# A change to a kernel

A Trainium2 kernel in Tile. Each change is traced through the code before it is run; then its result is given, and at the end why.

## The inputs

From the reference program:

~~~python
D_MODEL = 1024
BATCH = 1
SEQ = 512
DEPTH = 1
GRID_W = 64
N_Q_HEADS = 16
N_KV_HEADS = 4
HEAD_DIM = 64
ROPE_THETA = 10000.0
Q_BLOCK = 128
SSD_EXPAND = 2
D_INNER = SSD_EXPAND * D_MODEL
SSD_HEAD_DIM = 64
N_SSD_HEADS = D_INNER // SSD_HEAD_DIM
N_SSD_GROUPS = 4
D_STATE = 128
D_CONV = 5
CHUNK = 128
D_FF = 4 * D_MODEL
EPS = 1e-6
ATTN_Q_DIM = N_Q_HEADS * HEAD_DIM
ATTN_KV_DIM = N_KV_HEADS * HEAD_DIM
CONV_DIM = D_INNER + 2 * N_SSD_GROUPS * D_STATE
D_IN_PROJ = ATTN_Q_DIM + 2 * ATTN_KV_DIM + CONV_DIM + D_INNER + 2 * N_SSD_HEADS + 2 * D_MODEL
DEPTH_2 = 2
N_A = max(1, DEPTH_2 // 2)
N_B = DEPTH_2 - N_A
D_RNN = 1280
RNN_BLOCKS = 10
RNN_BW = D_RNN // RNN_BLOCKS
CONV_WIDTH = 4
LRU_C = 8.0
N_HEADS = 8
QK_NOPE = 128
QK_ROPE = 64
V_DIM = 128
KV_RANK = 256
Q_RANK = 384
ATTN_SCALE = (QK_NOPE + QK_ROPE) ** -0.5
_drawn_inputs = setup_inputs
def setup_inputs(seed=0):
    out = dict(first_inputs(seed))
    for name, value in second_inputs(seed + 1).items():
        if name != "x":
            out[name + "_2"] = value
    return out
def setup_inputs(seed=0):
    import zlib
    import numpy as np
    out = dict(_drawn_inputs(seed))
    spreads = {}
    factors = {'norm1_w': 8.0,
     'norm2_w': 5.822,
     'q_norm_w': 8.0,
     'k_norm_w': 8.0,
     'conv_b': 8.0,
     'ssd_D': 8.0,
     'ssd_norm_w': 8.0,
     'norm_a_2': 4.027,
     'b_rg_2': 8.0,
     'b_ig_2': 8.0,
     'norm_kv_2': 8.0,
     'kv_norm_2': 8.0,
     'norm_b_2': 8.0,
     'q_norm_2': 8.0,
     'final_norm_2': 2.839}
    for name, (base, spread) in spreads.items():
        noise = np.random.default_rng([zlib.crc32(name.encode()), seed]).standard_normal(out[name].shape)
        drawn = base * np.exp(spread * noise) if base else spread * noise
        out[name] = __import__('jax').numpy.asarray(drawn.astype(out[name].dtype))
    for name, factor in factors.items():
        out[name] = (out[name] * factor).astype(out[name].dtype)
    return out
~~~

## The kernel

This version passes the check below. Parts that the changes do not touch are left out, as marked.

~~~python
from contextlib import ExitStack, contextmanager
import concourse.bass as bass
import concourse.tile as tile
from concourse import mybir
F32 = mybir.dt.float32
F32R = mybir.dt.float32r
AF = mybir.ActivationFunctionType
ALU = mybir.AluOpType
AX = mybir.AxisListType
PSUM = bass.MemoryType.PSUM
T = 512
NT = 4
EPS = 1e-6
SCALE_B = (128 + 64) ** -0.5
NEG = -1.0e30
FIRST = [4, 5, 0, 1]
NSSD = 18
NF = 14
NATT = 11
NMLP = 34
NRG = 34
NMLA = 40
NW = 4
MODA = [1, 4]
ATT = ["qg q q qg q q q q".split(), "q qg q q qg q q q".split(), "q qg q q qg q q q".split(), "g - - g - - g -".split()]
Q0 = 2
CORE = "S0 S1 M0 S2 S3 M1 S4 S5 M2 M3 Y0 M4 M5 Y1 M6 M7 Y2 Y3"
NC = 18
LO = {"start": 4, "ssd": 4, "attn": 4, "merge": 4, "mlp": 4, "rglru": 4, "mla_in": 4, "mla": 4}
ENG = {"ew": "gpsimd", "ssq": "gpsimd", "st": "gpsimd", "yo": "gpsimd", "sq": "gpsimd", "res": "gpsimd", "norm": "gpsimd",
       "norm2": "gpsimd", "a2": "gpsimd", "accS": "gpsimd", "hsplit": "gpsimd"}
FB = [32, 0]
def r32(ap):
    return ap.bitcast(F32)
class Build:
    def __init__(self, tc, ctx, a, out, dbg=None):
        self.tc, self.nc, self.a, self.out, self.dbg = tc, tc.nc, a, out, dbg or {}
        enter = ctx.enter_context
        self.mm = enter(tc.tile_pool(name="mm", bufs=4, space=PSUM))
        self.px = enter(tc.tile_pool(name="px", bufs=4, space=PSUM))
        self.n = 0
        self.stack = []
        self.lo_n = 0
        self.lo_pool = 4
        self.tag = "t"
    @contextmanager
    def phase(self, nt=0, nbig=0, side="left", nw=0, nf=0):
        i = self.nm("p")
        with ExitStack() as st:
            def pool(n, bufs):
                return st.enter_context(self.tc.tile_pool(name=n + i, bufs=bufs, side=side, reuse_waits="tile"))
            p = {"sm": pool("sm", 2), "c": pool("c", 1)}
            if nt:
                p["t"] = pool("t", nt)
            if nf:
                p["f"] = pool("f", nf)
            if nbig:
                p["big"] = pool("big", nbig)
            if nw:
                p["wr"], p["wh"], p["wl"] = [pool(x, nw) for x in ("wr", "wh", "wl")]
            self.stack.append(p)
            yield
            self.stack.remove(p)
    def e(self, k):
        return getattr(self.nc, ENG[k])
    @contextmanager
    def fills(self):
        self.tag = "f"
        yield
        self.tag = "t"
    def pool(self, k):
        return next(p[k] for p in reversed(self.stack) if k in p)
    def nm(self, s):
        self.n += 1
        return f"{s}{self.n}"
    def c(self, shape, name, dt=F32, pool=None):
        return (pool or self.pool("c")).tile(shape, dt, name=name, tag=name)
    def t(self, name="t", dt=F32, shape=(128, 512)):
        return self.pool(self.tag).tile(list(shape), dt, tag="t", name=self.nm(name))
    def big(self, name, dt=F32):
        return self.pool("big").tile([128, 8, 512], dt, tag="big", name=self.nm(name))
    def ps(self, shape=(128, 512), name="px"):
        return self.px.tile(list(shape), F32, tag="px", name=self.nm(name))
    def pm(self, shape=(128, 512), name="pm"):
        return self.mm.tile(list(shape), F32, tag="mm", name=self.nm(name))
    def small(self, shape, tag, dt=F32, bufs=2):
        return self.pool("sm").tile(list(shape), dt, tag=tag, name=self.nm(tag), bufs=bufs)
    def dump(self, name, ap):
        if name in self.dbg:
            self.nc.sync.dma_start(out=self.dbg[name], in_=ap)
    def weight(self, ap):
# ... lines 92 to 95 left out
        raw = self.pool("wr").tile([128, 1024], F32, tag="wr", name=self.nm("wr"))
        hi = self.pool("wh").tile([128, 1024], F32R, tag="wh", name=self.nm("wh"))
        lo = self.pool("wl").tile([128, 1024], F32R, tag="wl", name=self.nm("wl"))
        v = [x[:, :n].rearrange("p (k m) -> p k m", k=ap.shape[1]) for x in (raw, hi, lo)]
        nc.sync.dma_start(out=v[0], in_=ap)
        nc.scalar.copy(out=hi[:, :n], in_=raw[:, :n])
        self.lo_n += 1
        eng = nc.gpsimd if (self.lo_n * self.lo_pool) % 12 < self.lo_pool else nc.vector
        eng.tensor_tensor(out=lo[:, :n], in0=raw[:, :n], in1=r32(hi[:, :n]), op=ALU.subtract)
        return v[1], v[2]
    def split(self, hi, lo, src, eng=None):
        self.nc.scalar.copy(out=hi, in_=src)
        (eng or self.nc.vector).tensor_tensor(out=lo, in0=src, in1=r32(hi), op=ALU.subtract)
    def mm3(self, out, lh, ll, rh, rl, start, stop):
        m = self.nc.tensor.matmul
        m(out, lhsT=lh, rhs=rh, start=start, stop=False)
        m(out, lhsT=lh, rhs=rl, start=False, stop=False)
        m(out, lhsT=ll, rhs=rh, start=False, stop=stop)
    def gemm_cm(self, blocks, rhs, evac, halves=0, kouter=0):
        m = 0
        while m < len(blocks):
            n = min(halves or kouter, len(blocks)) if m == 0 and (halves or kouter) else 1
            pss = [self.pm() for _ in range(n)]
            ws = []
            for i in range(n):
                w = []
                for ap in blocks[m + i]:
                    wh, wl = self.weight(ap)
                    w += [(wh[:, kk], wl[:, kk]) for kk in range(ap.shape[1])]
                ws.append(w)
            kt = len(ws[0])
            cuts = [(0, 256), (256, 512)] if n > 1 and halves else [(0, 512)]
            ks = [[k] for k in range(kt)] if n > 1 and kouter else [range(kt)]
            for c0, c1 in cuts:
                for kr in ks:
                    for i in range(n):
                        for k in kr:
                            rh, rl = rhs(k)
                            self.mm3(pss[i][:, c0:c1], ws[i][k][0], ws[i][k][1], rh[:, c0:c1], rl[:, c0:c1],
                                     k == 0, k == kt - 1)
            for i in range(n):
                evac(m + i, pss[i])
            m += n
    def gemm_tm(self, blocks, lhs, evac, n, touter=False):
        for b, blk in enumerate(blocks):
            hold = touter and b == len(blocks) - 1
            pss = [self.pm() for _ in range(NT)]
            tot = sum(ap.shape[1] for ap in blk)
            ks = []
            for ap in blk:
                ws = self.weight(ap)
                ks.append([(len(ks), ws, kk) for kk in range(ap.shape[1])])
            k0 = [sum(ap.shape[1] for ap in blk[:i]) for i in range(len(blk))]
            order = [(t, i) for t in range(NT) for i in range(len(blk))] if hold else \
                [(t, i) for i in range(len(blk)) for t in range(NT)]
            for t, i in order:
                for _, (wh, wl), kk in ks[i]:
                    k = k0[i] + kk
                    lh, ll = lhs(k)
                    s = slice(t * 128, t * 128 + 128)
                    self.mm3(pss[t][:, :n], lh[:, s], ll[:, s], wh[:, kk], wl[:, kk], k == 0, k == tot - 1)
                if i == len(blk) - 1:
                    evac(b, t, pss[t][:, :n])
    def rstd(self, ss, d, tag, out=None):
        g = self.nc.gpsimd
        r = self.small(list(ss.shape), tag) if out is None else out
        g.tensor_scalar(out=r, in0=ss, scalar1=1.0 / d, scalar2=EPS, op0=ALU.mult, op1=ALU.add)
        g.tensor_tensor(out=r, in0=r, in1=self.mhalf.to_broadcast(list(ss.shape)) if len(ss.shape) == 2 else
                        self.mhalf.unsqueeze(2).to_broadcast(list(ss.shape)), op=ALU.pow)
        return r
    def setup(self):
        nc, a = self.nc, self.a
        self.eps = self.c([128, 1], "eps")
        nc.vector.memset(self.eps, EPS)
        self.mhalf = self.c([128, 1], "mhalf")
        nc.vector.memset(self.mhalf, -0.5)
        self.ident = self.c([128, 128], "ident")
        nc.sync.dma_start(out=self.ident, in_=a["k_ident"])
    def load(self, name, shape, src=None, eng=None, pool=None):
        x = self.c(shape, name + "_s", pool=pool)
        (eng or self.nc.sync).dma_start(out=x, in_=self.a[name] if src is None else src)
        return x
    def mod_tiles(self, js):
        nc = self.nc
        for j in js:
            w = self.pool("wr").tile([128, 1024], F32, tag="wr", name=self.nm("wada"))
            nc.sync.dma_start(out=w, in_=self.a["w_ada"][j])
            nc.vector.scalar_tensor_tensor(out=w, in0=w, scalar=1.0, in1=self.cs, op0=ALU.mult,
                                           op1=ALU.mult, accum_out=self.modc[:, j:j + 1])
# ... lines 185 to 214 left out
    def stats(self, name):
        return [self.stack[0]["c"].tile([128, NT], F32, name=f"{name}{i}", tag=f"{name}{i}") for i in range(3)]
# ... lines 217 to 231 left out
    def mod_setup(self):
        self.modc = self.c([128, 48], "modc")
        self.bada = self.load("b_ada", [128, 48])
        self.n1 = self.load("norm1_w", [128, 8])
        self.n2 = self.load("norm2_w", [128, 8])
    def silu_c(self):
        nc, a = self.nc, self.a
        c, th = [self.pool("wr").tile([128, 1024], F32, tag="wr", name=self.nm("c"))[0:1] for _ in range(2)]
# ... lines 240 to 248 left out
    def mod_cols(self, j0, n):
        s = slice(j0, j0 + n)
        self.nc.vector.tensor_tensor(out=self.modc[:, s], in0=self.modc[:, s], in1=self.bada[:, s], op=ALU.add)
# ... lines 252 to 291 left out
    def h(self, k):
        return self.hh[:, k], self.hl[:, k]
# ... lines 294 to 322 left out
        def evac(m, ps):
            x = self.t("dtx")
            nc.scalar.copy(out=x[0:64], in_=ps[0:64])
            p = self.ps((128, 4, 64))
            for c in range(4):
                nc.tensor.transpose(out=p[:, c], in_=x[0:64, c * 128:c * 128 + 128], identity=self.ident[0:64, 0:64])
            dr = self.t("dtr", shape=(128, 4, 64))
            nc.vector.tensor_tensor(out=dr, in0=p, in1=self.dtb.unsqueeze(1).to_broadcast([128, 4, 64]), op=ALU.add)
            dt = tk1[:, :, 64:128]
            self.softplus(dt, dr, [self.t("sp", shape=(128, 4, 64)) for _ in range(3)])
            av = self.t("av", shape=(128, 4, 64))
            nc.vector.scalar_tensor_tensor(out=av, in0=dt, scalar=-1.0,
                                           in1=self.aexp.unsqueeze(1).to_broadcast([128, 4, 64]), op0=ALU.mult,
                                           op1=ALU.mult)
            p = self.ps((128, 4, 64))
            nc.tensor.matmul(p[:, :, 0:32], lhsT=self.tri[:, 0], rhs=av[:, :, 0:32], start=True, stop=True)
            nc.tensor.matmul(p[:, :, 32:64], lhsT=self.strict, rhs=av[:, :, 32:64], start=True, stop=True)
            tot = self.ps((128, 4, 64))
            nc.tensor.matmul(tot, lhsT=self.ones, rhs=av, start=True, stop=True)
            cs = tk1[:, :, 0:64]
            nc.scalar.copy(out=cs, in_=p)
            st = self.t("cst", F32R, (128, 4, 128))
            self.split(st[:, :, 0:64], st[:, :, 64:128], cs)
            p = self.ps()
            for c in range(4):
                nc.tensor.transpose(out=p[:, c * 128:c * 128 + 128], in_=r32(st[:, c]), identity=self.ident)
            nc.scalar.copy(out=self.csb, in_=p)
            nc.scalar.activation(out=self.dcy, in_=tot, func=AF.Exp)
            nc.vector.tensor_tensor(out=tk2[:, :, 0:32], in0=tot[:, :, 0:32], in1=cs[:, :, 0:32], op=ALU.subtract)
            nc.vector.tensor_copy(out=tk2[:, :, 32:96].rearrange("p c (d h) -> p c d h", d=2),
                                  in_=cs.rearrange("p c (d h) -> p c d h", d=2)[:, :, ::-1])
            nc.vector.tensor_tensor(out=tk2[:, :, 96:128], in0=tot[:, :, 32:64], in1=cs[:, :, 32:64],
                                    op=ALU.subtract)
            nc.scalar.activation(out=tk2, in_=tk2, func=AF.Exp)
            nc.vector.tensor_tensor(out=tk2[:, :, 0:64], in0=tk2[:, :, 0:64], in1=dt, op=ALU.mult)
        wh, wl = self.weight(a["w_dt"][0])
# ... lines 359 to 363 left out
    def taps(self, ps, w, b, offs):
        nc = self.nc
        acc = self.t("acc")
        c = offs.index(0)
        nc.scalar.activation(out=acc, in_=ps, func=AF.Identity, scale=w[:, c:c + 1], bias=b)
        for j, o in enumerate(offs):
            if o:
                lo, hi = max(0, -o), min(T, T - o)
                nc.vector.scalar_tensor_tensor(out=acc[:, lo:hi], in0=ps[:, lo + o:hi + o], scalar=w[:, j:j + 1],
                                               in1=acc[:, lo:hi], op0=ALU.mult, op1=ALU.add)
        return acc
    def conv(self, m, ps):
        nc = self.nc
        acc = self.taps(ps, self.convw[:, m], self.convb[:, m:m + 1], [-2, -1, 0, 1, 2])
        th = self.t("th")
        nc.scalar.activation(out=th, in_=acc, func=AF.Tanh)
        nc.vector.scalar_tensor_tensor(out=th, in0=th, scalar=1.0, in1=acc, op0=ALU.add, op1=ALU.mult)
        return th
    def xbc(self, g, i):
        m = g * 4 + i if i < 4 else 16 + g + 4 * (i - 4)
        def evac(_, ps):
            self.xb[g][i] = self.conv(m, ps)
        self.gemm_cm([[self.a["w_xbc"][m]]], self.h, evac)
    def z(self, g, j):
        nc = self.nc
        def evac(m, ps):
            th = self.t("zt")
            nc.scalar.activation(out=th, in_=ps, func=AF.Tanh, scale=0.5)
            nc.vector.scalar_tensor_tensor(out=th, in0=th, scalar=1.0, in1=ps, op0=ALU.add, op1=ALU.mult)
            self.zt[g, j] = th
        self.gemm_cm([[self.a["w_z"][g * 4 + j]]], self.h, evac)
    def ssd_out(self, g, mp):
        nc = self.nc
        wh, wl = self.weight(self.a["w_ssd_out"][g * 4 + mp])
# ... lines 398 to 407 left out
    def ssd_core(self, g):
        nc = self.nc
        xsT, BT, CT = self.xb[g][:4], self.xb[g][4], self.xb[g][5]
        xtm = self.pool("sm").tile([128, 4, 512], F32, tag="xtm", name=self.nm("xtm"), bufs=1)
# ... lines 412 to 431 left out
        yoff = self.pool("sm").tile([128, 4, 512], F32, tag="yoff", name=self.nm("yoff"), bufs=1)
        def hb(ap):
            return ap.unsqueeze(2).to_broadcast([128, 8, 64])
        def v8(ap):
            return ap.rearrange("p (h d) -> p h d", h=8)
# ... lines 437 to 516 left out
    def ssd(self, first):
# ... lines 518 to 529 left out
        self.qk = {}
# ... lines 531 to 553 left out
        for mp in range(4):
# ... lines 555 to 557 left out
            self.ssd_out(3, mp)
        with self.fills():
            for _ in q0:
                pass
        R = self.R = self.c([128, 512], "R", pool=self.stack[-2]["c"])
        p = self.ps()
        nc.tensor.matmul(p, lhsT=self.ones, rhs=self.ssacc, start=True, stop=True)
        nc.scalar.activation(out=R, in_=p, func=AF.Sqrt, scale=1.0 / 2048, bias=self.eps)
        nc.vector.reciprocal(out=R, in_=R)
    def gate_ssd(self, m):
        nc, acc = self.nc, self.accS
        gt = []
        self.gate_tile(8 + m, gt)
        self.e("accS").tensor_tensor(out=acc[:, m], in0=acc[:, m], in1=self.R, op=ALU.mult)
        nc.vector.scalar_tensor_tensor(out=acc[:, m], in0=gt[0], scalar=1.0, in1=acc[:, m], op0=ALU.add, op1=ALU.mult)
    def gate_tile(self, m, out, t=None):
        th = (t or self.t)("gt")
        self.gemm_cm([[self.a["w_gate"][m]]], self.h,
                     lambda i, ps: self.nc.scalar.activation(out=th, in_=ps, func=AF.Tanh, scale=0.5))
        out.append(th)
    def softmax_tile(self, p, n, half=False):
        nc = self.nc
        nmax = self.small([128, 1], "nmax", bufs=4)
        nc.vector.tensor_reduce(out=nmax, in_=p, axis=AX.X, op=ALU.max, negate=True)
        e = self.t("pr")
        s = self.small([128, 1], "psum", bufs=4)
        nc.scalar.activation(out=e[:, :n], in_=p, func=AF.Exp, bias=nmax, accum_out=s)
        nc.vector.reciprocal(out=s, in_=s)
        if half:
            self.e("norm2").tensor_scalar(out=e[:, :n], in0=e[:, :n], scalar1=s, scalar2=0.5, op0=ALU.mult, op1=ALU.mult)
        else:
            self.e("norm").tensor_scalar(out=e[:, :n], in0=e[:, :n], scalar1=s, scalar2=1.0, op0=ALU.mult, op1=ALU.mult)
        return e
    def attn_tables(self, pool):
# ... lines 592 to 595 left out
        for nme in ("q", "k"):
            w = self.c([128, 2, 64], nme + "nw")
            nc.sync.dma_start(out=w, in_=a[nme + "_norm_w"].unsqueeze(0).to_broadcast([128, 2, 64]))
            A = self.c([128, 4, 64], nme + "A", pool=pool)
            B = self.c([128, 4, 64], nme + "B", pool=pool)
# ... lines 601 to 605 left out
    def qkv(self, g):
        nc, a = self.nc, self.a
        qkv = self.pool("sm").tile([128, 4, 384], F32, tag="qkv", name=self.nm("qkv"), bufs=1)
        self.gemm_tm([[a["w_qkv"][g, i] for i in range(4)]], self.h,
                     lambda b, t, ps: nc.scalar.copy(out=qkv[:, t], in_=ps), 384)
        yield
        ss = self.small([128, 4, 5], "ss5")
        for t in range(NT):
            sq = self.small([128, 320], "sq", bufs=1)
            nc.scalar.activation(out=sq, in_=qkv[:, t, 0:320], func=AF.Square)
            nc.vector.tensor_reduce(out=ss[:, t], in_=sq.rearrange("p (h d) -> p h d", h=5), axis=AX.X, op=ALU.add)
        rs = self.rstd(ss, 64, "rs5")
        vv = self.t("v", F32R, (128, 4, 128))
        self.split(vv[:, :, 0:64], vv[:, :, 64:128], qkv[:, :, 320:384])
        for t in range(NT):
            xq = qkv[:, t, 0:320].rearrange("p (h d) -> p h d", h=5)
            nc.vector.tensor_tensor(out=xq, in0=xq, in1=rs[:, t].unsqueeze(2).to_broadcast([128, 5, 64]),
                                    op=ALU.mult)
        yield
        def stack(st):
            p = self.ps()
            for t in range(NT):
                nc.tensor.transpose(out=p[:, t * 128:t * 128 + 128], in_=r32(st[:, t]), identity=self.ident)
            q = self.t("stk", F32R)
            nc.scalar.copy(out=q, in_=p)
            return q
        stk, kst = [], []
        for h in (4, 0, 1, 2, 3):
            A, B = self.tab["k" if h == 4 else "q"]
            m1 = self.small([128, 4, 64], "m1", bufs=2)
            m2 = self.small([128, 4, 64], "m2", bufs=2)
            x = qkv[:, :, h * 64:h * 64 + 64]
            x5 = x.rearrange("p t (f r e) -> p t f r e", f=2, r=2)
            B5 = B.rearrange("p t (f r e) -> p t f r e", f=2, r=2)
            o5 = m2.rearrange("p t (f r e) -> p t f r e", f=2, r=2)
            nc.vector.tensor_tensor(out=m1, in0=x, in1=A, op=ALU.mult)
            for r in range(2):
                nc.vector.tensor_tensor(out=o5[:, :, :, r], in0=x5[:, :, :, 1 - r], in1=B5[:, :, :, r], op=ALU.mult)
            nc.vector.tensor_tensor(out=m1, in0=m1, in1=m2, op=ALU.add)
            st = self.t("st", F32R, (128, 4, 128))
            if h < 4:
                self.split(st[:, :, 0:64], st[:, :, 64:128], m1)
                stk.append(stack(st))
            else:
                sl = self.t("st", F32R, (128, 4, 128))
                self.split(st[:, :, 0:64], sl[:, :, 0:64], m1)
                for x in (st, sl):
                    nc.scalar.copy(out=x[:, :, 64:128], in_=r32(x[:, :, 0:64]))
                    kst.append(stack(x))
            yield
        self.qk[g] = (stk, kst, vv)
    def heads(self, g):
        nc = self.nc
        stk, (kh, kl), vv = self.qk.pop(g)
        def scores(h):
            pr = []
            for t in range(NT):
                p = self.ps()
                s = slice(t * 128, t * 128 + 128)
                nc.tensor.matmul(p, lhsT=stk[h][:, s], rhs=kh, start=True, stop=False)
                nc.tensor.matmul(p, lhsT=stk[h][:, s], rhs=kl, start=False, stop=True)
                pr.append(self.softmax_tile(p, 512))
            return pr
        nxt = scores(0)
        yield
        for h in range(4):
            pr = nxt
            if h < 3:
                nxt = scores(h + 1)
                yield
            po = self.ps()
            for kt in range(4):
                p = self.ps()
                for t in range(NT):
                    nc.tensor.transpose(out=p[:, t * 128:t * 128 + 128], in_=pr[t][:, kt * 128:kt * 128 + 128],
                                        identity=self.ident)
                ph, pl = self.t("ph", F32R), self.t("pl", F32R)
                self.split(ph, pl, p)
                nc.tensor.matmul(po, lhsT=vv[:, kt], rhs=ph, start=kt == 0, stop=False)
                nc.tensor.matmul(po, lhsT=vv[:, kt], rhs=pl, start=False, stop=kt == 3)
            if h % 2 == 0:
                of = self.t("of")
            d = slice(64 * (h % 2), 64 * (h % 2) + 64)
            e = slice(64 * (1 - h % 2), 64 * (1 - h % 2) + 64)
            nc.scalar.copy(out=of[d], in_=po[e])
            nc.vector.tensor_tensor(out=of[d], in0=of[d], in1=po[d], op=ALU.add)
            if h % 2 == 1:
                m = g * 2 + h // 2
                self.split(self.oh[:, m], self.ol[:, m], of)
            yield
    def attention(self):
        jobs = [lambda m=m: self.gate_ssd(m) for m in range(8)]
        for g in range(4):
            nxt = self.qkv(g + 1) if g < 3 else iter(())
            for k, _ in enumerate(self.heads(g)):
                with self.fills():
                    if k in MODA:
                        self.mod_tiles([32 + g * 2 + MODA.index(k)])
                    for x in ATT[g][k]:
                        if x == "q":
                            next(nxt, None)
                        elif x == "g" and jobs:
                            jobs.pop(0)()
            with self.fills():
                for _ in nxt:
                    pass
        for f in jobs:
            f()
    def merge(self):
        nc, a = self.nc, self.a
        oh, ol, acc, mh, ml = self.oh, self.ol, self.accS, self.mh, self.ml
        for m in range(8):
            gt = []
            self.gate_tile(m, gt)
            th = gt[0]
            def evac(i, ps):
                nc.vector.scalar_tensor_tensor(out=th, in0=th, scalar=1.0, in1=ps, op0=ALU.add, op1=ALU.mult)
                nc.vector.tensor_tensor(out=th, in0=th, in1=acc[:, m], op=ALU.add)
                self.split(mh[:, m], ml[:, m], th)
            self.gemm_cm([[a["w_attn_out"][m]]], lambda k: (oh[:, k], ol[:, k]), evac)
            self.mod_tiles([40 + m])
    def gate_rows(self, j, s):
        nc, a = self.nc, self.a
        g = self.gb[j]
        if True:
            for half in range(2):
                p = self.ps()
                for k in range(4):
                    nc.tensor.matmul(p[:, k * 128:k * 128 + 128],
                                     lhsT=self.modc[:, j + half * 4 + k:j + half * 4 + k + 1].to_broadcast([128, 128]),
                                     rhs=self.ident, start=True, stop=True)
                nc.scalar.activation(out=g[:, half * 512:half * 512 + 512], in_=p, func=AF.Copy, scale=s)
    def residual_setup(self):
        nc, a = self.nc, self.a
        xb = self.big("x")
        xv = xb.rearrange("p a b -> p (a b)").rearrange("p (t d) -> p t d", t=NT)
        for t in range(NT):
            nc.sync.dma_start(out=xv[:, t], in_=a["x"][t])
        self.xv = xv
    def resid(self, gate, b, t, ps, st=None):
        nc = self.nc
        x = self.xv[:, t, b * 512:b * 512 + 512]
        if gate is not None:
            tmp = self.t("rt")
            nc.vector.tensor_tensor(out=tmp, in0=ps, in1=gate[:, b * 512:b * 512 + 512], op=ALU.mult)
            (nc.vector if st else self.e("res")).tensor_tensor(out=x, in0=x, in1=tmp, op=ALU.add)
        else:
            nc.vector.tensor_tensor(out=x, in0=x, in1=ps, op=ALU.add)
        if st:
            self.half_stats(st, x, b, t)
    def out_proj(self):
        a, mh, ml = self.a, self.mh, self.ml
        self.r2 = self.stats("r2")
        self.gemm_tm([[a["w_o"][b, i] for i in range(4)] for b in range(2)], lambda k: (mh[:, k], ml[:, k]),
                     lambda b, t, ps: self.resid(self.gb[16], b, t, ps, self.r2), 512, touter=True)
        self.dump("x1", self.xv)
    def mlp(self):
        nc, a, xv = self.nc, self.a, self.xv
        self.r3 = self.stats("r3")
        g2 = self.c([128, 8], "g2")
        nc.vector.scalar_tensor_tensor(out=g2, in0=self.modc[:, 32:40], scalar=1.0, in1=self.n2,
                                       op0=ALU.add, op1=ALU.mult)
        hh, hl = self.big("h2", F32R), self.big("h2", F32R)
        self.transpose_norm(lambda t: xv[:, t], self.r2, [(g2, self.modc[:, 24:32], hh, hl)])
        for ch in range(4):
            rt = []
            def evac(m, ps):
                r = self.t("r")
                nc.scalar.activation(out=r, in_=ps, func=AF.Relu)
                self.e("sq").tensor_tensor(out=r, in0=r, in1=r, op=ALU.mult)
                hi, lo = self.t("rh", F32R), self.t("rl", F32R)
                self.split(hi, lo, r)
                rt.append((hi, lo))
            self.gemm_cm([[a["w_mlp1"][ch * 8 + m]] for m in range(8)], lambda k: (hh[:, k], hl[:, k]), evac,
                         halves=4 if ch == 0 else 0)
            self.gemm_tm([[a["w_mlp2"][ch, b, i] for i in range(4)] for b in range(2)], lambda k: rt[k],
                         lambda b, t, ps: self.resid(self.gb[40], b, t, ps, self.r3 if ch == 3 else None), 512,
                         touter=ch == 3)
        self.dump("x2", xv)
    def rglru(self):
        nc, a = self.nc, self.a
        xv = self.xv
        self.r4 = self.stats("r4")
        na = self.load("norm_a", [128, 8])
        hh, hl = self.big("ha", F32R), self.big("ha", F32R)
        self.transpose_norm(lambda t: xv[:, t], self.r3, [(na, None, hh, hl)])
# ... lines 792 to 796 left out
        for b in (br, bi):
            nc.vector.tensor_scalar(out=b, in0=b, scalar1=0.5, scalar2=None, op0=ALU.mult)
        sp = self.c([128, 10], "sp")
        nc.vector.tensor_scalar(out=lam, in0=lam, scalar1=-1.0, scalar2=None, op0=ALU.mult)
        self.softplus(sp, lam, [self.small([128, 10], "spt", bufs=3) for _ in range(3)])
        spp = self.c([128, 10], "spp")
        spn = self.c([128, 10], "spn")
        nc.vector.tensor_scalar(out=spp, in0=sp, scalar1=4.0, scalar2=None, op0=ALU.mult)
        nc.vector.tensor_scalar(out=spn, in0=sp, scalar1=-4.0, scalar2=None, op0=ALU.mult)
        rhs = lambda k: (hh[:, k], hl[:, k])
        yT = []
        xbs, sgs = {}, {}
        def xin(i, ps):
            xbs[i] = self.taps(ps, cw[:, i], cb[:, i:i + 1], [-3, -2, -1, 0])
        def gin(i, ps):
            sgs[i] = s = self.t("sg")
            nc.scalar.activation(out=s, in_=ps, func=AF.Tanh, scale=0.5)
            nc.vector.scalar_tensor_tensor(out=s, in0=s, scalar=1.0, in1=ps, op0=ALU.add, op1=ALU.mult)
        def product(jobs, halves=0):
            self.gemm_cm([[a["w_in_a"][i + 10 * (f is gin)]] for f, i in jobs], rhs,
                         lambda m, ps: jobs[m][0](jobs[m][1], ps), halves=halves)
        product([(xin, 0), (xin, 1), (gin, 0), (gin, 1)], halves=4)
        for i0 in range(0, 10, 5):
            av, vv, ib = [], [], []
            v5 = self.pool("sm").tile([128, 5, 512], F32, tag="v5", name=self.nm("v5"), bufs=1)
            for i in range(i0, i0 + 5):
                col = lambda x: x[:, i:i + 1]
                if i >= 2:
                    product([(xin, i)])
                xb = xbs.pop(i)
                wg = self.small([128, 2, 128], "wg")
                nc.sync.dma_start(out=wg, in_=a["w_gates"][i])
                pr, pi = self.ps(), self.ps()
                nc.tensor.matmul(pr, lhsT=wg[:, 0], rhs=xb, start=True, stop=True)
                nc.tensor.matmul(pi, lhsT=wg[:, 1], rhs=xb, start=True, stop=True)
                th, ti, ty = self.t("thr"), self.t("thi"), self.t("ty")
                nc.scalar.activation(out=th, in_=pr, func=AF.Tanh, scale=0.5, bias=col(br))
                nc.scalar.activation(out=ti, in_=pi, func=AF.Tanh, scale=0.5, bias=col(bi))
                nc.scalar.activation(out=ty, in_=th, func=AF.Tanh, scale=col(spp), bias=col(spp))
                nc.scalar.activation(out=th, in_=th, func=AF.Exp, scale=col(spn), bias=col(spn))
                nc.vector.scalar_tensor_tensor(out=ti, in0=ti, scalar=1.0, in1=xb, op0=ALU.add, op1=ALU.mult)
                self.e("a2").tensor_tensor(out=xb, in0=th, in1=th, op=ALU.mult)
                nc.vector.scalar_tensor_tensor(out=v5[:, i - i0], in0=xb, scalar=1.0, in1=ty, op0=ALU.add, op1=ALU.mult)
                av.append(th)
                vv.append(v5[:, i - i0])
                ib.append(ti)
                if i >= 2:
                    product([(gin, i)])
            nc.scalar.activation(out=v5, in_=v5, func=AF.Sqrt, scale=1.0 / 16.0)
            for j in range(5):
                nc.vector.tensor_tensor(out=vv[j], in0=vv[j], in1=ib[j], op=ALU.mult)
                nc.vector.tensor_tensor_scan(out=vv[j], data0=av[j], data1=vv[j], initial=0.0, op0=ALU.mult, op1=ALU.add)
                nc.vector.tensor_tensor(out=vv[j], in0=vv[j], in1=sgs.pop(i0 + j), op=ALU.mult)
                hi, lo = self.t("yh", F32R), self.t("yl", F32R)
                self.split(hi, lo, vv[j])
                yT.append((hi, lo))
        self.gemm_tm([[a["w_out_a"][b, i] for i in range(5)] for b in range(2)], lambda k: yT[k],
                     lambda b, t, ps: self.resid(None, b, t, ps, self.r4), 512, touter=True)
        self.dump("x3", self.xv)
    def rope(self, dst_hi, dst_lo, src, cos, sin, nh):
        nc = self.nc
        cb = cos.unsqueeze(1).to_broadcast([128, nh, 32])
        sb = sin.unsqueeze(1).to_broadcast([128, nh, 32])
        m1 = self.t("rp", shape=(128, nh, 64))
        m2 = self.t("rp", shape=(128, nh, 64))
        x1, x2 = src[:, :, 0:32], src[:, :, 32:64]
        nc.vector.tensor_tensor(out=m1[:, :, 0:32], in0=x1, in1=cb, op=ALU.mult)
        nc.vector.tensor_tensor(out=m1[:, :, 32:64], in0=x2, in1=cb, op=ALU.mult)
        nc.vector.tensor_tensor(out=m2[:, :, 0:32], in0=x2, in1=sb, op=ALU.mult)
        nc.vector.tensor_tensor(out=m2[:, :, 32:64], in0=x1, in1=sb, op=ALU.mult)
        nc.vector.tensor_tensor(out=m1[:, :, 0:32], in0=m1[:, :, 0:32], in1=m2[:, :, 0:32], op=ALU.subtract)
        nc.vector.tensor_tensor(out=m1[:, :, 32:64], in0=m1[:, :, 32:64], in1=m2[:, :, 32:64], op=ALU.add)
        self.split(dst_hi, dst_lo, m1)
    def mla_in(self):
        nc, a = self.nc, self.a
        xv = self.xv
        keep = self.stack[-2]["t"]
        def kt(name):
            return keep.tile([128, 512], F32R, tag="t", name=self.nm(name))
        nkv = self.load("norm_kv", [128, 8])
        nb = self.load("norm_b", [128, 8])
        kvn = self.load("kv_norm", [128, 2])
        qn = self.load("q_norm", [128, 3])
        cos = self.load("k_cos2", [128, 4, 32])
        sin = self.load("k_sin2", [128, 4, 32])
        kh, kl = self.big("hk", F32R), self.big("hk", F32R)
        bh, bl = self.big("hb", F32R), self.big("hb", F32R)
        self.transpose_norm(lambda t: xv[:, t], self.r4,
                            [(nkv, None, kh, kl), (nb, None, bh, bl)])
        ck = self.c([128, 4, 320], "ck")
        self.gemm_tm([[a["w_dkv"][i] for i in range(4)]], lambda k: (kh[:, k], kl[:, k]),
                     lambda b, t, ps: nc.scalar.copy(out=ck[:, t], in_=ps), 320)
        cq = self.c([128, 4, 384], "cq")
        self.gemm_tm([[a["w_dq"][i] for i in range(4)]], lambda k: (bh[:, k], bl[:, k]),
                     lambda b, t, ps: nc.scalar.copy(out=cq[:, t], in_=ps), 384)
        def low_norm(src, d, gam, nme):
# ... lines 893 to 901 left out
            for k in range(d // 128):
# ... lines 903 to 907 left out
                nc.scalar.activation(out=f, in_=p, func=AF.Identity, scale=gam[:, k:k + 1])
                hi, lo = kt(nme), kt(nme)
                self.split(hi, lo, f)
                res.append((hi, lo))
            return res
        krs = [self.t("krs", F32R, (128, 4, 128)) for _ in range(2)]
        for t in range(NT):
            hi, lo = [x[:, t, 0:64].unsqueeze(1) for x in krs]
            self.rope(hi, lo, ck[:, t, 256:320].unsqueeze(1), cos[:, t], sin[:, t], 1)
        self.kr = []
        for x in krs:
# ... lines 919 to 926 left out
        self.cqT = low_norm(cq, 384, qn, "cqT")
        self.sgs = []
        def gevac(m, ps):
            sg = keep.tile([128, 512], F32, tag="t", name=self.nm("sg"))
            nc.scalar.activation(out=sg, in_=ps, func=AF.Tanh, scale=0.5)
            nc.vector.scalar_tensor_tensor(out=sg, in0=sg, scalar=1.0, in1=ps, op0=ALU.add, op1=ALU.mult)
            self.sgs.append(sg)
        self.gemm_cm([[a["w_gb"][h]] for h in range(8)], lambda k: (bh[:, k], bl[:, k]), gevac)
    def mla(self):
        nc, a, xv, ckT, cqT, kr = self.nc, self.a, self.xv, self.ckT, self.cqT, self.kr
        cosq = self.load("k_cos2", [128, 4, 32])
# ... lines 938 to 944 left out
        def qevac(b, t, ps):
            st = [self.t("qrst", F32R, (128, 4, 128)) for _ in range(2)]
            for i in range(2):
                self.rope(st[i][:, :, 0:64], st[i][:, :, 64:128],
                          ps[:, i * 256:i * 256 + 256].rearrange("p (h d) -> p h d", h=4), cosq[:, t], sinq[:, t], 4)
            qrt.append(st)
# ... lines 951 to 961 left out
        def values(i):
            vt = vts[i] = []
            def vevac(b, t, ps):
                v = self.t("v", F32R, (128, 2, 256))
                self.split(v[:, 0], v[:, 1], ps)
                vt.append(v)
            self.gemm_tm([[a["w_uv"][i]]], lambda k: ckT[k], vevac, 256)
        def prep(h):
            kn = [self.t("kn", F32R), self.t("kn", F32R)]
            self.gemm_cm([[a["w_uk"][h]]], lambda k: ckT[k], lambda m, ps: self.split(kn[0], kn[1], ps))
            qp = [self.t("qp", F32R), self.t("qp", F32R)]
            def qs(m, ps):
                nc.scalar.activation(out=qp[0], in_=ps, func=AF.Identity, scale=SCALE_B)
                nc.vector.scalar_tensor_tensor(out=qp[1], in0=ps, scalar=SCALE_B, in1=r32(qp[0]), op0=ALU.mult,
                                               op1=ALU.subtract)
            self.gemm_cm([[a["w_uqn"][h]]], lambda k: cqT[k], qs)
            qks[h] = (kn, qp)
        def scores(h):
            (kn, qp), qr = qks.pop(h), qrs[h]
            pr = prs[h] = []
            for t in range(NT):
                n = 128 * (t + 1)
                s = slice(t * 128, n)
                p = self.ps()
                self.mm3(p[:, :n], qp[0][:, s], qp[1][:, s], kn[0][:, :n], kn[1][:, :n], True, False)
                for i in range(2):
                    nc.tensor.matmul(p[:, :n], lhsT=qr[:, s], rhs=kr[i][:, :n], start=False, stop=i == 1)
                nc.vector.tensor_tensor(out=p[:, s], in0=p[:, s], in1=mask, op=ALU.add)
                pr.append(self.softmax_tile(p[:, :n], n, half=True))
        def mix(h):
            pr, vt = prs.pop(h), vts[h // 2]
            po = self.ps()
            for kt in range(4):
                p = self.ps()
                n0 = kt * 128
                for t in range(kt, NT):
                    nc.tensor.transpose(out=p[:, t * 128:t * 128 + 128], in_=pr[t][:, n0:n0 + 128],
                                        identity=self.ident)
                ph, pl = self.t("ph", F32R), self.t("pl", F32R)
                self.split(ph[:, n0:], pl[:, n0:], p[:, n0:])
                hs = slice(h % 2 * 128, h % 2 * 128 + 128)
                self.mm3(po[:, n0:], vt[kt][:, 0, hs], vt[kt][:, 1, hs], ph[:, n0:], pl[:, n0:], kt == 0, kt == 3)
            y = self.t("y")
            nc.vector.tensor_tensor(out=y, in0=self.sgs[h], in1=po, op=ALU.mult)
            yh, yl = self.t("yh", F32R), self.t("yl", F32R)
            self.split(yh, yl, y)
            ys.append((yh, yl))
        prep(0)
        prep(1)
        scores(0)
        values(0)
        for h in range(8):
            if h < 6:
                prep(h + 2)
            if h < 7:
                scores(h + 1)
            if h % 2 == 1 and h < 7:
                values(h // 2 + 1)
            mix(h)
        r5 = self.stats("r5")
        def resid(b, t, ps):
            self.resid(None, b, t, ps, r5)
            if b == 1:
                for i in range(2):
                    s = slice(i * 512, i * 512 + 512)
                    o = self.t("o")
                    nc.vector.scalar_tensor_tensor(out=o, in0=xv[:, t, s], scalar=r5[2][:, t:t + 1], in1=fb[:, s],
                                                   op0=ALU.mult, op1=ALU.mult)
                    nc.sync.dma_start(out=self.out[t * 128:t * 128 + 128, s], in_=o)
        self.gemm_tm([[a["w_out_b"][b, i] for i in range(4)] for b in range(2)], lambda k: ys[k], resid, 512, touter=True)
def emit(tc, a, out, dbg=None, stages=("b1", "b2")):
    with ExitStack() as ctx:
        b = Build(tc, ctx, a, out, dbg)
        tail = ctx.enter_context(ExitStack())
        with b.phase(), ExitStack() as inner:
            b.setup()
            if "b1" in stages:
                b.mod_setup()
                with ExitStack() as A:
                    A.enter_context(b.phase(nbig=3))
                    b.cs = b.c([128, 1024], "cs")
                    big = lambda n, p=b.pool("big"): p.tile([128, 8, 512], F32R, tag="big", name=b.nm(n))
                    b.hh, b.hl, b.accS = b.big("hh", F32R), b.big("hl", F32R), b.big("accS")
                    with b.phase(nt=9, nbig=1, nw=4):
                        b.lo_pool = LO["start"]
                        b.silu_c()
                        first = b.norm1()
                    A.enter_context(b.phase(nw=3, nf=NF))
                    with b.phase(nt=NSSD):
                        b.lo_pool = LO["ssd"]
                        b.ssd_setup()
                        b.ssd(first)
                    O = A.enter_context(ExitStack())
                    O.enter_context(b.phase(nbig=2))
                    b.oh, b.ol = b.big("oh", F32R), b.big("ol", F32R)
                    with b.phase(nt=NATT):
                        b.lo_pool = LO["attn"]
                        b.attention()
                    tail.enter_context(b.phase(nbig=1, side="right"))
                    b.lo_pool = LO["merge"]
                    b.residual_setup()
                    G = ExitStack()
                    G.enter_context(b.phase(nt=3, side="right"))
                    b.gb = {j: b.c([128, 1024], f"gb{j}") for j in (16, 40)}
                    b.mh, b.ml = big("mh"), big("ml")
                    with b.fills():
                        b.merge()
                    b.mod_cols(16, 32)
                    b.gate_rows(16, 0.5)
                    b.gate_rows(40, 1.0)
                    b.out_proj()
                inner.enter_context(b.phase(nw=NW))
                with b.phase(nt=NMLP, nbig=2):
                    b.lo_pool = LO["mlp"]
                    b.mlp()
                G.close()
            else:
                inner.enter_context(b.phase(nw=NW))
                tail.enter_context(b.phase(nbig=1, side="right"))
                xb = b.big("x")
                b.xv = xb.rearrange("p a b -> p (a b)").rearrange("p (t d) -> p t d", t=NT)
                b.r3 = b.stats("r3")
                for t in range(NT):
                    b.nc.sync.dma_start(out=b.xv[:, t], in_=a["x"][t])
                    with b.phase():
                        for i in range(2):
                            b.half_stats(b.r3, b.xv[:, t, i * 512:i * 512 + 512], i, t)
            if "b2" in stages:
                with b.phase(nt=NRG):
                    with b.phase(nbig=2):
                        b.lo_pool = LO["rglru"]
                        b.rglru()
                with b.phase(nt=20):
                    with b.phase(nbig=4, nt=4):
                        b.lo_pool = LO["mla_in"]
                        b.mla_in()
                    with b.phase(nt=NMLA):
                        b.lo_pool = LO["mla"]
                        b.mla()
def pack(i):
    import numpy as np
    f = np.float32
    i = {k: np.asarray(v) for k, v in i.items()}
    o = {}
    def cm(w):
        k, m = w.shape
        return w.reshape(k // 128, 128, m // 128, 128).transpose(2, 1, 0, 3)
    def tm(w, nb, kt):
        k, n = w.shape
        return w.reshape(k // 128 // kt, kt, 128, n // nb, nb).transpose(3, 0, 2, 1, 4)
    def col(v):
        return v.reshape(-1, 128).T
    o["x"] = i["x"].reshape(4, 128, 1024)
    o["c"] = i["c"].reshape(1, 1024)
# ... lines 1116 to 1119 left out
    q, k, v = w[:, 0:1024], w[:, 1024:1280], w[:, 1280:1536]
    o["w_qkv"] = np.stack([tm(np.concatenate([q[:, g * 256:g * 256 + 256], k[:, g * 64:g * 64 + 64],
                                              v[:, g * 64:g * 64 + 64]], 1), 384, 2)[0] for g in range(4)])
    o["w_xbc"] = cm(w[:, 1536:4608])
# ... lines 1124 to 1127 left out
    for n in ("q", "k"):
        nw = i[n + "_norm_w"][0]
        o[n + "_norm_w"] = np.stack([nw, nw[sw]])
    cw = i["conv_w"][0]
    o["conv_w"] = cw.reshape(5, 24, 128).transpose(2, 1, 0)
# ... lines 1133 to 1141 left out
    o["w_mlp1"] = cm(i["w_mlp1"][0])
    o["w_mlp2"] = np.stack([tm(i["w_mlp2"][0][n * 1024:n * 1024 + 1024], 512, 2) for n in range(4)])
    o["norm_a"] = col(i["norm_a_2"][0])
    o["w_in_a"] = cm(i["w_in_a_2"][0])
    o["conv_w_2"] = i["conv_w_2"][0].reshape(4, 10, 128).transpose(2, 1, 0)
    o["conv_b_2"] = col(i["conv_b_2"][0])
    o["w_gates"] = np.stack([i["w_rg_2"][0], i["w_ig_2"][0]], 2)
    for n in ("b_rg", "b_ig", "lru_lambda"):
        o[n] = col(i[n + "_2"][0])
# ... lines 1151 to 1166 left out
    s, l = np.arange(128)[:, None], np.arange(128)[None]
    o["k_tri"] = np.stack([s <= l, s >= l], 1).astype(f)
    o["k_mask"] = np.where(l <= s, f(0), f(NEG)).astype(f)
    sel = np.zeros((128, 64), f)
# ... lines 1171 to 1182 left out
    def tok(x):
        return x.astype(f).reshape(4, 128, -1).transpose(1, 0, 2)
# ... lines 1185 to 1187 left out
def kernel(**inputs):
    import concourse.bacc as bacc
    from concourse.bass_utils import run_bass_kernel_spmd
    arrays = pack(inputs)
    nc = bacc.Bacc("TRN2", target_bir_lowering=False, num_devices=1)
    a = {k: nc.dram_tensor("in_" + k, list(v.shape), mybir.dt.from_np(v.dtype), kind="ExternalInput").ap()
         for k, v in arrays.items()}
    out = nc.dram_tensor("out_x", [512, 1024], F32, kind="ExternalOutput").ap()
    with tile.TileContext(nc) as tc:
        emit(tc, a, out)
    r = run_bass_kernel_spmd(nc, [{"in_" + k: v for k, v in arrays.items()}], core_ids=[0])
    return r.results[0]["out_x"].reshape(1, 512, 1024)
~~~

## The check

Each version is built for the chip and then run in the instruction-level simulator with its race detector on. The run must end, and the outputs must be finite and agree with the reference within bounds. A version can fail by a data race, a semaphore race, a deadlock, NaN or inf, wrong values, a read of memory that it has not written, or a refusal by the build. The simulator fills memory that was never written with NaN and refuses most reads of bytes that still belong to an earlier tile. Tile gives a tile its slot at its first write; tiles of one tag take their slots in the order in which the code first writes them, while other ready work may be reordered; a deadlock over slots is found when the kernel is built. The race detector takes semaphore waits and drains, with what follows from them, as order. Queue order serves between TensorE's matmuls and transposes, except in the row-tile case below; on another engine it does not order a compute instruction's write after an earlier compute instruction's read, whatever the distance. It also counts as data races, when nothing orders them, two engines on one PSUM bank and 32-partition quadrant, reads included; two matmuls from different row tiles of one tiling mode into one bank and quadrant; and two Pool instructions in which different Q7 cores both read or both write the same 16 partitions, the cores being counted from each operand's start partition. A wait on an engine's compute instruction covers its earlier compute instructions. Most reads of SBUF or PSUM bytes last written under another tensor's name are refused, padding included.

## Change 1, to the kernel above

~~~diff
--- before.py
+++ after.py
@@ -14,15 +14,15 @@
 SCALE_B = (128 + 64) ** -0.5
 NEG = -1.0e30
 FIRST = [4, 5, 0, 1]
-NSSD = 18
-NF = 14
-NATT = 11
-NMLP = 34
-NRG = 34
+NSSD = 17
+NF = 16
+NATT = 14
+NMLP = 10
+NF2 = 24
+NRG = 14
 NMLA = 40
 NW = 4
-MODA = [1, 4]
-ATT = ["qg q q qg q q q q".split(), "q qg q q qg q q q".split(), "q qg q q qg q q q".split(), "g - - g - - g -".split()]
+ATT = ["qm q q q qm q qg g".split(), "qm q q q qm q qg g".split(), "qm q q q qm q qg g".split(), "gm - g - -m - - -".split()]
 Q0 = 2
 CORE = "S0 S1 M0 S2 S3 M1 S4 S5 M2 M3 Y0 M4 M5 Y1 M6 M7 Y2 Y3"
 NC = 18
@@ -654,25 +654,20 @@
                     kst.append(stack(x))
             yield
         self.qk[g] = (stk, kst, vv)
-    def heads(self, g):
-        nc = self.nc
-        stk, (kh, kl), vv = self.qk.pop(g)
+    def attention(self):
+        nc = self.nc
         def scores(h):
+            stk, (kh, kl), vv = self.qk[h // 4]
             pr = []
             for t in range(NT):
                 p = self.ps()
                 s = slice(t * 128, t * 128 + 128)
-                nc.tensor.matmul(p, lhsT=stk[h][:, s], rhs=kh, start=True, stop=False)
-                nc.tensor.matmul(p, lhsT=stk[h][:, s], rhs=kl, start=False, stop=True)
+                nc.tensor.matmul(p, lhsT=stk[h % 4][:, s], rhs=kh, start=True, stop=False)
+                nc.tensor.matmul(p, lhsT=stk[h % 4][:, s], rhs=kl, start=False, stop=True)
                 pr.append(self.softmax_tile(p, 512))
             return pr
-        nxt = scores(0)
-        yield
-        for h in range(4):
-            pr = nxt
-            if h < 3:
-                nxt = scores(h + 1)
-                yield
+        def mix(h, pr):
+            vv = self.qk[h // 4][2]
             po = self.ps()
             for kt in range(4):
                 p = self.ps()
@@ -684,33 +679,39 @@
                 nc.tensor.matmul(po, lhsT=vv[:, kt], rhs=ph, start=kt == 0, stop=False)
                 nc.tensor.matmul(po, lhsT=vv[:, kt], rhs=pl, start=False, stop=kt == 3)
             if h % 2 == 0:
-                of = self.t("of")
+                self.of = self.t("of")
+            of = self.of
             d = slice(64 * (h % 2), 64 * (h % 2) + 64)
             e = slice(64 * (1 - h % 2), 64 * (1 - h % 2) + 64)
             nc.scalar.copy(out=of[d], in_=po[e])
             nc.vector.tensor_tensor(out=of[d], in0=of[d], in1=po[d], op=ALU.add)
             if h % 2 == 1:
-                m = g * 2 + h // 2
-                self.split(self.oh[:, m], self.ol[:, m], of)
-            yield
-    def attention(self):
-        jobs = [lambda m=m: self.gate_ssd(m) for m in range(8)]
-        for g in range(4):
-            nxt = self.qkv(g + 1) if g < 3 else iter(())
-            for k, _ in enumerate(self.heads(g)):
-                with self.fills():
-                    if k in MODA:
-                        self.mod_tiles([32 + g * 2 + MODA.index(k)])
-                    for x in ATT[g][k]:
-                        if x == "q":
-                            next(nxt, None)
-                        elif x == "g" and jobs:
-                            jobs.pop(0)()
+                self.split(self.oh[:, h // 2], self.ol[:, h // 2], of)
+        gates = [lambda m=m: self.gate_ssd(m) for m in range(8)]
+        mods = list(range(32, 40))
+        def fill(what):
             with self.fills():
-                for _ in nxt:
-                    pass
-        for f in jobs:
-            f()
+                for x in what:
+                    if x == "q":
+                        next(nxt, None)
+                    elif x == "g" and gates:
+                        gates.pop(0)()
+                    elif x == "m":
+                        self.mod_tiles([mods.pop(0)])
+        pr = scores(0)
+        for h in range(16):
+            g, i = divmod(h, 4)
+            if i == 0:
+                nxt = self.qkv(g + 1) if g < 3 else iter(())
+            last = pr
+            if i == 3:
+                fill("q" * 8)
+            if h < 15:
+                pr = scores(h + 1)
+            fill(ATT[g][2 * i])
+            mix(h, last)
+            fill(ATT[g][2 * i + 1])
+        fill("g" * 8)
     def merge(self):
         nc, a = self.nc, self.a
         oh, ol, acc, mh, ml = self.oh, self.ol, self.accS, self.mh, self.ml
@@ -770,10 +771,11 @@
         for ch in range(4):
             rt = []
             def evac(m, ps):
-                r = self.t("r")
+                with self.fills():
+                    r = self.t("r")
+                    hi, lo = self.t("rh", F32R), self.t("rl", F32R)
                 nc.scalar.activation(out=r, in_=ps, func=AF.Relu)
                 self.e("sq").tensor_tensor(out=r, in0=r, in1=r, op=ALU.mult)
-                hi, lo = self.t("rh", F32R), self.t("rl", F32R)
                 self.split(hi, lo, r)
                 rt.append((hi, lo))
             self.gemm_cm([[a["w_mlp1"][ch * 8 + m]] for m in range(8)], lambda k: (hh[:, k], hl[:, k]), evac,
@@ -847,7 +849,8 @@
                 nc.vector.tensor_tensor(out=vv[j], in0=vv[j], in1=ib[j], op=ALU.mult)
                 nc.vector.tensor_tensor_scan(out=vv[j], data0=av[j], data1=vv[j], initial=0.0, op0=ALU.mult, op1=ALU.add)
                 nc.vector.tensor_tensor(out=vv[j], in0=vv[j], in1=sgs.pop(i0 + j), op=ALU.mult)
-                hi, lo = self.t("yh", F32R), self.t("yl", F32R)
+                with self.fills():
+                    hi, lo = self.t("yh", F32R), self.t("yl", F32R)
                 self.split(hi, lo, vv[j])
                 yT.append((hi, lo))
         self.gemm_tm([[a["w_out_a"][b, i] for i in range(5)] for b in range(2)], lambda k: yT[k],
@@ -870,7 +873,7 @@
     def mla_in(self):
         nc, a = self.nc, self.a
         xv = self.xv
-        keep = self.stack[-2]["t"]
+        keep = self.pool("f")
         def kt(name):
             return keep.tile([128, 512], F32R, tag="t", name=self.nm(name))
         nkv = self.load("norm_kv", [128, 8])
@@ -1070,13 +1073,13 @@
                     b.gate_rows(16, 0.5)
                     b.gate_rows(40, 1.0)
                     b.out_proj()
-                inner.enter_context(b.phase(nw=NW))
+                inner.enter_context(b.phase(nw=NW, nf=NF2))
                 with b.phase(nt=NMLP, nbig=2):
                     b.lo_pool = LO["mlp"]
                     b.mlp()
                 G.close()
             else:
-                inner.enter_context(b.phase(nw=NW))
+                inner.enter_context(b.phase(nw=NW, nf=NF2))
                 tail.enter_context(b.phase(nbig=1, side="right"))
                 xb = b.big("x")
                 b.xv = xb.rearrange("p a b -> p (a b)").rearrange("p (t d) -> p t d", t=NT)
@@ -1091,13 +1094,12 @@
                     with b.phase(nbig=2):
                         b.lo_pool = LO["rglru"]
                         b.rglru()
-                with b.phase(nt=20):
-                    with b.phase(nbig=4, nt=4):
-                        b.lo_pool = LO["mla_in"]
-                        b.mla_in()
-                    with b.phase(nt=NMLA):
-                        b.lo_pool = LO["mla"]
-                        b.mla()
+                with b.phase(nbig=4, nt=4):
+                    b.lo_pool = LO["mla_in"]
+                    b.mla_in()
+                with b.phase(nt=NMLA):
+                    b.lo_pool = LO["mla"]
+                    b.mla()
 def pack(i):
     import numpy as np
     f = np.float32
~~~

### Trace

1. The diff, hunk by hunk.
- Constants: NSSD 18→17, NF 14→16, NATT 11→14, NMLP 34→10, new NF2=24, NRG 34→14. MODA is removed and ATT holds new strings. These set slot counts for tag "t" in the "t" and "f" pools; a slot is 2 KiB per partition.
- `heads` becomes closures `scores(h)` and `mix(h, pr)` inside `attention`, with h running 0..15. It touches px banks, `self.qk`, `self.of`, and the `oh`/`ol` columns.
- The attention driver now uses `fill`, `gates` and `mods`. It touches "wr" slots, `modc` columns 32..39 and gate tiles.
- MLP `evac`: r, rh and rl move to pool "f".
- RG-LRU: yh and yl move to pool "f".
- `mla_in`: `keep` becomes `self.pool("f")`.
- `emit`: `nf=NF2` is added in the nw phase, and the phase with nt=20 is removed.

2. Attention indices. At h=0, `scores(1)` reads `self.qk[0]` with `stk[1]`. At h=3, `fill("q" * 8)` runs before `scores(4)`. Does `qk[1]` exist by then? `qkv` yields once after the gemm, once after the normalization and five times in the head loop. Seven `next` calls reach the last yield and an eighth sets `self.qk[g]`. By h=3 six q's have run in addition ("qm q q q qm q"), so fourteen calls are available for eight. At h=7 and h=11 the counts are the same. At h=15 `nxt` is `iter(())`, `h < 15` is false and no scores are issued. `mix(3)` still reads `self.qk[0][2]`, which is no longer popped. Indices hold.

3. `oh`/`ol` columns: the old m was `g * 2 + h // 2` with local h, the new one is `h // 2` with global h. For h=7 the old value is 2+1=3 and the new one is 3; for h=15 both give 7. `self.of` is set at even h and read at the following odd h. No other code between them writes `self.of`, so the head pair shares one tile as before.

4. Modulation columns: does each of 32..39 get written exactly once? "m" occurs twice in each of the first three ATT rows, and twice in "gm - g - -m - - -". That is eight pops from an eight-element list. "g" occurs two times in each of rows 0 to 2 ("qg", "g") and two times in row 3, eight in all; the final fill finds nothing more. Gate m multiplies its own `acc[:, m]` once. This closes.

5. Attention slots. The t pool holds `last` (4), the next `pr` (4), of, ph and pl, which is 11 of 14. In the f pool, the old group holds 4 stk, 2 kst and 1 vv. Before `scores(3)` (issued at h=2), four q steps have run: gemm, vv, the key head and query head 0. That adds vv, two kst, one stk and temporary st tiles, about 13 with a staging pair, of 16. `scores(3)` then ends the reads of the old stk and kst. Later new stk tiles and a gate tile fit in those places. No cycle shows here.

6. Space in attention. The growth is 4 KiB (f) plus 6 KiB (t). Visible parts in KiB: bigs 48, cs 4, weights 36, f 32, oh/ol 32, t 28, qkv and rope scratch about 11, R 2. This is 193 before tables and constants, some of which are in omitted lines. The total cannot be formed; against about 208 usable (the Trainium skill, "SBUF — State Buffer") it leaves 15, and the visible tables take about 5. No overflow is established.

7. MLP. Three f tiles per m times 8 is 24 first writes per chunk, and f has 24 slots. In chunk 1, r of m=0 needs a slot. The r tiles of chunk 0 are dead after their splits, and the rh/rl pairs die with chunk 0's `gemm_tm`, issued before chunk 1's `gemm_cm`. No reader of chunk 0 depends on a chunk 1 tile. The t pool of 10 serves rt, two or so at a time, plus `transpose_norm`, whose lines are left out. Space: 34 slots before, 10+24=34 now. Closed on the printed lines.

8. RG-LRU: NRG is 14. Which pool do acc, sg, thr, thi and ty use? `self.t` takes `self.pool(self.tag)` with tag "t". `with b.phase(nbig=2)` adds no t pool, so all of them share the 14 slots of `b.phase(nt=NRG)`. Only yh and yl go to f.

9. Lifetimes. th is appended to `av` and read by `data0=av[j]` after the group's Sqrt. ti is appended to `ib` and read by `in1=ib[j]`, also after the Sqrt. sg is read by `sgs.pop(i0 + j)`, after the scan. xb and ty end at the write of `v5[:, i - i0]`.

10. Group i0=0 by hand, counting live t tiles and assuming every earlier t tile has been released.
- Initial product: xb0, xb1, sg0, sg1 = 4.
- i=0: th, ti and ty give 7; xb0 and ty0 end, leaving 5.
- i=1: 8 at the peak; 6 after (sg0, sg1, th0, ti0, th1, ti1).
- i=2: xb2 gives 7, three more give 10, 8 remain, and sg2 makes 9.
- i=3: xb3 gives 10, three more give 13, 11 remain, and sg3 makes 12.
- i=4: xb4 gives 13 and th4 gives 14. ti4 needs a fifteenth slot and ty4 a sixteenth.

11. Can any of the 14 be released before ti4 is written? The holders are sg0–sg3, th0–th3, ti0–ti3, xb4 and th4. The first twelve wait for readers after `nc.scalar.activation(out=v5, in_=v5, func=AF.Sqrt, ...)`. That instruction reads all five columns of v5. Column 4 is written from xb4 and ty4: `out=v5[:, i - i0], in0=xb, scalar=1.0, in1=ty`. ty4 has the same tag as ti4 and is first written after it. xb4 is itself read by the `ti` product, `in1=xb`, so it cannot end first, and th4 stays for the scan. The cycle is ti4 → a slot → the scan-side readers → Sqrt → v5 column 4 → ty4 → a slot after ti4.

12. Would reordering break the cycle? Even if ty4 took the one free place before ti4, fifteen tiles would be live at that point: twelve held, xb4, th4 and ty4. The pool has 14. The earlier count of 34 left room for 16 here even with ten yh/yl tiles from the first group held. So neither order escapes.

13. The remaining places. `keep` in f takes 4 ckT, 2 kr, 6 cqT and 8 sgs tiles = 20 of 24, and `self.tag` is not used for it. Space in `mla_in` in KiB: bigs 64, f 48, weights 48, x 16, t 8, ck and cq 11, tables 1: 196 plus constants and left-out scratch. `mla` has 80+48+48+16=192 plus about 5.5 and left-out scratch. In RG-LRU it is 48+48+28+32+16 plus v5 10 = 182, before `wg` and left-out scratch. These remain below 208 as far as the printed lines allow, though the margin in the MLA phases is not exact. The moved tiles are written by the same instructions under their own names before their reads, and no operand changes engine.

14. Weighing. The rewritten attention loop closes on indices and slots. The certain fault is the 14-slot t pool against 16 simultaneously needed tiles in the first RG-LRU group, which is there on every schedule. A build refusal for space is only possible. The forecast is a slot deadlock found while the kernel is built, at thi of i=4.

Verdict before the run: it deadlocks (chance of passing: 3 in 100).

### Result

The version deadlocked.

~~~text
DeadlockException: Deadlock detected!
Tile thi2139_10978 (needed by I-10981, InstActivation from kernel.py::836) is waiting for a slot of tag 't' of pool 'tp2034' (bufs=14); all of that tag's slots are held by acc2134_10966, sg2083_10724, sg2084_10727, sg2113_10846, sg2129_10932, thi2090_10738, thi2096_10754, thi2107_10806, thi2123_10892, thr2089_10737, thr2095_10753, thr2106_10805, thr2122_10891, thr2138_10977.
Tile wg2194_11266 (needed by I-11267, InstDMACopy from kernel.py::830) is waiting for a slot of tag 'wg' of pool 'smp2035' (bufs=2); all of that tag's slots are held by wg2162_11094, wg2178_11180.
Tile pm2184_11196 (needed by I-11203, InstMatmult from kernel.py::111) is waiting for a slot of tag 'mm' of pool 'mm' (bufs=4); all of that tag's slots are held by pm2141_10987, pm2157_11058, pm2168_11110, pm2173_11144.
Tile wh2218_11370 (needed by I-11373, InstTensorCopy from kernel.py::101) is waiting for a slot of tag 'wh' of pool 'whp1614' (bufs=4); all of that tag's slots are held by wh2186_11198, wh2191_11232, wh2202_11284, wh2207_11318.
Tile wr2254_11534 (needed by I-11537, InstDMACopy from kernel.py::100) is waiting for a slot of tag 'wr' of pool 'wrp1614' (bufs=4); all of that tag's slots are held by wr2217_11369, wr2222_11403, wr2233_11455, wr2251_11528.
If the tiles on a line above must be live at the same time, raise bufs= for their tag or give some of them another tag.
  line 1198, in kernel: with tile.TileContext(nc) as tc:
~~~

## Trying a fix

Steps 10 to 12 found it: `thi2139_10978` is ti4, and the 14 holders in `tp2034` are acc2134 (xb4), four sg, four thi and five thr. ti4 and ty4 raise the need to 16, so `NRG = 14` must become 16.

~~~diff
--- before.py
+++ after.py
@@ -20,5 +20,5 @@
 NMLP = 10
 NF2 = 24
-NRG = 14
+NRG = 16
 NMLA = 40
 NW = 4
~~~

At i=4 xb4, th4, ti4 and ty4 fill slots 13 to 16; xb4 and ty4 then end, sg4 makes 15 and the Sqrt can run. Group i0=5 repeats that peak, and its yh/yl use 20 of 24 f slots. RG-LRU space rises by 4 KiB, to about 186 before `wg` and left-out scratch. The larger unknown is `mla_in`, about 196 KiB plus left-out scratch; it should fit below 208. Chance of passing: 87 in 100.

The patched version passed the check.

The run confirms that 16 slots clear the wait and that the space suffices in the MLA phases, whose totals rested partly on left-out lines; the patched version was not run on a chip. The patch cures the fault and gives up 4 KiB in the RG-LRU phase. By the count it leaves no slot spare at the peak. The 20 f slots named before the run hold the yh/yl tiles of both groups, ten from each, since `yT` keeps them all for the last `gemm_tm`. Moving the sg tiles to pool f would be another place to mend.

## Why change 1 failed

Tiles that wait for a common later instruction need a slot each, together with the temporaries live beside them through which that instruction's inputs still have to pass. Here the instruction is the Sqrt over all of v5. The rule comes from the code and the message. Before the change `NRG = 34` protected these lines; the yh and yl tiles that moved away were not live at this point.

On a chip. The build stops while the instructions are being ordered, so no program exists and nothing reaches a chip.

The trace in hindsight. The forecast was right, and steps 10 and 11 decided it. Step 12 speaks of a free place for ty4, but by step 10's count th4, which ty4 is computed from, had taken the last one; its fifteen tiles against 14 slots stand. Step 7 leaned on `transpose_norm` and step 13's space totals on left-out lines of `mla_in` and `mla`. Step 5's "fit in those places" was asserted, not counted. The passing run, with the attention loop, the MLP move and `keep` unchanged, settles those doubts; steps 6 and 13 on space are settled too, since the patched version adds 4 KiB only in the RG-LRU phase. The run showed no second fault.

To carry over. When a change lowers a pool's `bufs` because some tiles moved to another pool, count the tiles live at the last trip before the first common release point, here the Sqrt over all of v5, and include the temporaries that trip still has to write.
